# A change to a kernel

A Trainium2 kernel in raw Bass. Each change is traced through the code before it is run; then its result is given, and at the end why.

## The inputs

From the reference program:

~~~python
D_MODEL = 1024
BATCH = 1
SEQ = 512
DEPTH = 1
DEC_BATCH = 1
DEC_SEQ = 512
PAST_LEN = 128
GRID_W = 64
QBLK = 128
D_PLE = 256
EPS = 1e-6
H_A = 4
DH_A = 64
W_A = H_A * 2 * DH_A
H_B = 8
KV_B = 2
REP_B = H_B // KV_B
DH_B = 64
W_B = H_B * DH_B
ROPE_THETA = 10000.0
H_C = 8
DH_C = 64
W_C = H_C * DH_C
NA_ROWS = 8
NA_COLS = 16
T5_BUCKETS = 32
T5_MAX_DIST = 128
IN_SIZES = (
    2 * H_A * DH_A, 2 * H_A * DH_A, W_A, W_A,
    W_B, KV_B * DH_B, KV_B * DH_B, W_B,
    W_C, W_C, W_C, W_C,
    3 * D_MODEL,
)
IN_W = sum(IN_SIZES)
kernel_name = "hybrid_diff_gqa_natten_encoder"
_drawn_inputs = setup_inputs
def setup_inputs(seed: int = 0) -> dict:
    key = jax.random.key(seed)
    ks = jax.random.split(key, 20)
    f32 = jnp.float32
    def nrm(k, shape, scale):
        return jax.random.normal(k, shape, f32) * scale
    return {
        "x_prompt": nrm(ks[0], (BATCH, SEQ, D_MODEL), 1.0),
        "x_sample": nrm(ks[1], (DEC_BATCH, DEC_SEQ, D_MODEL), 1.0),
        "p_prompt": nrm(ks[2], (DEPTH, BATCH, SEQ, D_PLE), 1.0),
        "p_sample": nrm(ks[3], (DEPTH, DEC_BATCH, DEC_SEQ, D_PLE), 1.0),
        "t5_table": nrm(ks[4], (T5_BUCKETS, 2 * H_A), 0.2),
        "pre_norm_g": 1.0 + nrm(ks[5], (DEPTH, D_MODEL), 0.1),
        "w_in": nrm(ks[6], (DEPTH, D_MODEL, IN_W), D_MODEL ** -0.5),
        "lambda_qk": nrm(ks[7], (DEPTH, 4, DH_A), 0.1),
        "subln_g": 1.0 + nrm(ks[8], (DEPTH, 2 * DH_A), 0.1),
        "q_norm_g": 1.0 + nrm(ks[9], (DEPTH, DH_B), 0.1),
        "k_norm_g": 1.0 + nrm(ks[10], (DEPTH, DH_B), 0.1),
        "na_rpb": nrm(ks[11], (DEPTH, H_C, 2 * NA_ROWS - 1, 2 * NA_COLS - 1), 0.2),
        "w_branch_a": nrm(ks[12], (DEPTH, W_A, D_MODEL), W_A ** -0.5),
        "w_branch_b": nrm(ks[13], (DEPTH, W_B, D_MODEL), W_B ** -0.5),
        "w_branch_c": nrm(ks[14], (DEPTH, W_C, D_MODEL), W_C ** -0.5),
        "w_out": nrm(ks[15], (DEPTH, D_MODEL, D_MODEL), D_MODEL ** -0.5),
        "post_norm_g": 1.0 + nrm(ks[16], (DEPTH, D_MODEL), 0.1),
        "w_ple_proj": nrm(ks[17], (DEPTH, D_PLE, D_MODEL), D_PLE ** -0.5),
        "w_ple_gate": nrm(ks[18], (DEPTH, D_MODEL, D_MODEL), D_MODEL ** -0.5),
    }
def setup_inputs(seed=0):
    import zlib
    import numpy as np
    out = dict(_drawn_inputs(seed))
    spreads = {}
    factors = {'q_norm_g': 8.0, 'k_norm_g': 8.0, 'na_rpb': 3.795}
    for name, (base, spread) in spreads.items():
        noise = np.random.default_rng([zlib.crc32(name.encode()), seed]).standard_normal(out[name].shape)
        drawn = base * np.exp(spread * noise) if base else spread * noise
        out[name] = __import__('jax').numpy.asarray(drawn.astype(out[name].dtype))
    for name, factor in factors.items():
        out[name] = (out[name] * factor).astype(out[name].dtype)
    return out
~~~

## The kernel

This version passes the check below. Parts that the changes do not touch are left out, as marked.

~~~python
import concourse.bass as bass
from concourse import mybir
from contextlib import ExitStack
F32 = mybir.dt.float32
F32R = mybir.dt.float32r
ALU = mybir.AluOpType
ACT = mybir.ActivationFunctionType
AX = mybir.AxisListType
P = 128
D = 1024
KC = D // P
TOK = 1024
TILES = TOK // P
GROUPS = 2
SEQ = TOK // GROUPS
QT = SEQ // P
# ... lines 17 to 19 left out
HD = 64
UNITS = 4
# ... lines 22 to 29 left out
SCALE = HD ** -0.5
NEG = -3.0e38
LEAD = 8
TILES_A = UNITS * TILES
TILES_C = UNITS * TILES
BEFORE_C = 2 * UNITS * TILES
# ... lines 36 to 41 stand in the diff
B_N = {("q", 1): 0, ("g", 0): 1, ("g", 1): 2, ("q", 2): 3, ("g", 2): 4, ("q", 3): 5, ("g", 3): 6, ("m", 0): 7,
       ("m", 1): 8}
B_HEAD = [("q", 1, 0, 0, KC)]
# ... lines 45 to 82 stand in the diff
B_ORDER = b_ends(B_HEAD) + [half for T in range(TILES_B) for half in B_ENDS[T]] + b_ends(B_TAIL)
B_SPLITS = {0: [2], 4: [3], TILES + 3: [4], TILES + 7: [5], 2 * TILES + 3: [6], 2 * TILES + 7: [7],
# ... lines 85 to 89 left out
C_BIAS = [0, 2 * P, 2 * P, 5 * P]
C_PARTS = [(1, 2), (0, 3), (0, 2)]
C_FIRST = [0, 2 * P, 5 * P]
# ... lines 93 to 99 left out
N_C = 58
# ... lines 101 to 108 left out
def build_program(nc, w_qkvg_a, w_qg_b, w_qkvg_c, w_gates, w_branch, w_out, w_pg, w_pe,
# ... lines 110 to 112 left out
    with ExitStack() as ctx:
        def sb(name, shape, dt=F32):
            return ctx.enter_context(nc.sbuf_tensor(name, shape, dt))
        def sem(name):
            return ctx.enter_context(nc.semaphore(name))
# ... lines 118 to 127 left out
        v_hi = sb("v_hi", [P, TILES, 3 * HD], F32R)
        v_lo = sb("v_lo", [P, TILES, 3 * HD], F32R)
        vg = sb("vg", [P, TOK])
        pt_hi = sb("pt_hi", [P, 2, QT, SEQ], F32R)
        pt_lo = sb("pt_lo", [P, 2, QT, SEQ], F32R)
# ... lines 133 to 140 left out
        ps = ctx.enter_context(nc.psum_tensor("ps", [P, 8, 512], F32))
# ... lines 142 to 163 left out
        f_turned = sem("t5_bias_in_psum")
# ... lines 165 to 167 left out
        raw_used = sem("raw_bias_spread")
        bias_ready = sem("bias_ready")
        w_in_slot = [sem("stage0_in"), sem("stage1_in")]
        w_hi_done = sem("w_hi_done")
        w_ready = sem("w_split")
        block_done = sem("block_done")
        half_done = sem("half_block_done")
# ... lines 175 to 179 left out
        va_turned = sem("a_v_turned")
        va_hi_done = sem("a_v_hi_done")
        va_ready = sem("a_v_split")
# ... lines 183 to 189 stand in the diff
        x_pow = sem("x_rstd_ready")
        x_scaled = sem("x_scaled")
        x_turned = sem("x_turned")
# ... lines 193 to 199 left out
        v_hi_done = sem("v_hi_done")
# ... lines 201 to 203 left out
        head_pow = sem("head_rstd")
        rotated = sem("rotated")
# ... lines 206 to 212 stand in the diff
        scales_ready = sem("scales_ready")
        scaled = sem("second_half_scaled")
        normed = sem("probs_normed")
        p_turned = sem("probs_turned")
        p0_turned = sem("probs_half0_turned")
        pt0_hi_done = sem("pt_half0_hi_done")
        pt0_ready = sem("pt_half0_split")
# ... lines 220 to 226 stand in the diff
        b_squared = sem("b_q_squared")
        b_var = sem("b_q_variance")
        b_pow = sem("b_q_rstd")
        b_rotated = sem("b_q_rotated")
        b_added = sem("b_q_rope_added")
        b_roped = sem("b_q_rope_done")
        b_back = sem("b_q_turned_back")
        qb_hi_done = sem("b_q_hi_done")
        qb_ready = sem("b_q_split")
        gb_tanh = sem("b_gate_tanh_done")
        gb_ready = sem("b_gate_ready")
        y_sq = sem("y_squared")
        y_ready = sem("y_written")
        ss_done = sem("y_squares_summed")
        ss_saved = sem("y_squares_saved")
        y_pow = sem("y_rstd")
# ... lines 243 to 251 left out
        pool_step = sem("gpsimd_step")
# ... lines 253 to 266 left out
        r_pow = sem("out_rstd")
# ... lines 268 to 279 left out
        banks = lambda b: ps[:, b:b + 2, :].rearrange("p b n -> p (b n)")
# ... lines 281 to 308 left out
        def skewed(base, first, dims):
# ... lines 310 to 317 stand in the diff
            j = T % TILES
# ... lines 319 to 327 left out
        def half_bank(T):
            return 6 + T % 2
# ... lines 330 to 364 left out
            def done(self, eng, instruction):
                instruction.then_inc(self.counter, 1)
                self.n += 1
                eng.wait_ge(self.counter, self.base + self.n)
# ... lines 369 to 376 left out
        def _(sp):
# ... lines 378 to 455 left out
            for i in range(1, UNITS):
                for k in range(2):
                    load_w(N_C + 4 * i + k, k, w_qkvg_c[4 * i + k])
                load_raw_c(i)
                for k in range(2, 4):
                    load_w(N_C + 4 * i + k, k % 2, w_qkvg_c[4 * i + k])
# ... lines 462 to 468 stand in the diff
            for k in range(2):
                load_w(N_OUT + k, k, w_out[EARLY + k])
            sp.wait_ge(out_w_split, LEAD + EARLY)
            sp.dma_start(vg[:, :], post_g.broadcast_to([P, D])).then_inc(g_in, 16)
# ... lines 473 to 498 left out
        def _(pool):
            steps = Steps(pool_step)
# ... lines 501 to 507 stand in the diff
                pool.wait_ge(x_var, LEAD + c + 1)
                inv_sqrt(x_rstd[:, 2 * c:2 * c + 2], x_ss[:, 2 * c:2 * c + 2], x_pow)
# ... lines 510 to 540 left out
            for i in range(UNITS):
# ... lines 542 to 549 left out
                y_rstd(2 * i)
# ... lines 551 to 559 stand in the diff
            split_merge(0, range(0, 1))
            pool.wait_ge(head_var, LEAD + 2)
            inv_sqrt(head_rstd, head_ss, head_pow)
# ... lines 563 to 592 left out
            def spread_bias_c(i, part):
# ... lines 594 to 598 left out
                first = C_FIRST[part]
                for e in range(2):
# ... lines 601 to 606 left out
                    if part == 2:
                        done.then_inc(raw_used, 1)
                    elif e == 1:
                        done.then_inc(bias_ready, 1)
# ... lines 611 to 618 stand in the diff
                spread_bias_c(0, part)
            for n in range(2, 4):
                split_w(N_C + n, n % 2)
# ... lines 622 to 648 left out
            for k in range(KC):
                cols = slice(k * 512, (k + 1) * 512)
                split_w(N_PG[1] + k, k % 2, dst=pg_parts[1][1][:, cols], width=512, hi=pg_parts[1][0][:, cols])
        @block.tensor
# ... lines 653 to 659 stand in the diff
            pe.sem_inc(block_done, LEAD + N_MERGE[0])
            def project_part(slot, bank, k, first, last):
                for part, (w, h) in enumerate([(w_hi, h_hi), (w_hi, h_lo), (w_lo, h_hi)]):
                    for g in range(GROUPS):
# ... lines 664 to 682 left out
            def turn(src, bank, signal):
                for t in range(TILES):
# ... lines 685 to 692 stand in the diff
                q_cols, k_cols = slice(t * P, (t + 1) * P), slice(g * SEQ, (g + 1) * SEQ)
                for part, (q, k) in enumerate([(q_hi, k_hi), (q_hi, k_lo), (q_lo, k_hi)]):
                    for e in range(2):
                        rows = slice(e * HD, (e + 1) * HD)
# ... lines 697 to 814 left out
            def turn_half(src, bank, signal):
                for k in range(QT):
                    done = nc.tensor.transpose(ps[:, bank, k * P:(k + 1) * P], src[:, k * P:(k + 1) * P], ident[:, :])
                done.then_inc(signal, 1)
            def turn_queries(r):
                bank, plain, _, _ = rope_half(r)
                pe.wait_ge(b_plain, LEAD + r + 1)
# ... lines 822 to 843 stand in the diff
                    pe.wait_ge(mg_tanh, LEAD + KC)
                elif name == "q":
                    pe.wait_ge(gb_ready, LEAD + 2 * unit - 2 + g)
                elif name == "g" and g == 0 and unit == 0:
# ... lines 848 to 858 left out
            def project_b(pieces):
                for name, unit, g, first, end in pieces:
# ... lines 861 to 868 left out
                    if end == KC:
                        done.then_inc(bh_done, 1)
            def step_b(T):
# ... lines 872 to 879 stand in the diff
                if t == 7 and T in BACK_AT:
# ... lines 881 to 885 left out
            def score_c(T):
# ... lines 887 to 890 left out
                for part, (q, k) in enumerate([(q_hi, k_hi), (q_hi, k_lo), (q_lo, k_hi)]):
                    for e in range(2):
                        rows = slice(e * HD, (e + 1) * HD)
# ... lines 894 to 904 left out
            def turn_c(T, e):
# ... lines 906 to 915 left out
                done.then_inc(p0_turned if e == 0 else p_turned, 1)
            def turn_values_c(T, c):
                pe.wait_ge(va_plain, LEAD + 2 * UNITS + c + 1)
                for j in range(QT):
# ... lines 920 to 939 stand in the diff
                a = LEAD + 2 * UNITS
# ... lines 941 to 954 left out
            def project_pieces(T, pieces):
                for name, unit, g, bank, k in pieces:
                    if k == 0:
                        start_half_c(T, name, unit, g)
                    slot = 1 if name in ("k", "g", "m1") else 0
                    for part, (w, h) in enumerate([(w_hi, h_hi), (w_hi, h_lo), (w_lo, h_hi)]):
                        done = mm(ps[:, bank, :], w[:, slot, k * P:(k + 1) * P], h[:, k, g * SEQ:(g + 1) * SEQ],
                                  start=k == 0 and part == 0, stop=k == KC - 1 and part == 2)
                    if k == KC - 1:
                        done.then_inc(half_done, 1)
            def step_c(T):
# ... lines 966 to 982 stand in the diff
            def merge_branch(b, f, n, slot):
                if isinstance(f, int) and f == KC - 1:
                    pe.wait_ge(merged, LEAD + b * KC + KC - 2)
                elif branch_bank(f):
# ... lines 987 to 1070 left out
            for T in range(TILES_B):
                project_b(B_TABLE[T][0])
# ... lines 1073 to 1082 stand in the diff
            for n, bank in [(0, 4), (1, 2)]:
                pe.wait_ge(w_ready, LEAD + N_C + n + 1)
# ... lines 1085 to 1092 left out
            for T in range(TILES_C):
# ... lines 1094 to 1103 stand in the diff
                a_hi, a_lo = lhs[c]
                first = isinstance(i, int) and i == 0 and c == 0
                if first:
# ... lines 1107 to 1162 left out
                embed(e)
        @block.scalar
# ... lines 1165 to 1171 stand in the diff
                act.sem_inc(signal, LEAD)
            for signal in (q_hi_done, k_hi_done, v_hi_done):
                act.sem_inc(signal, LEAD + UNITS)
# ... lines 1175 to 1184 left out
            def q_to_hi(u, bank):
                act.wait_ge(scores, LEAD + 8 * u)
                to_hi(q_hi[:, :], bank, SCALE, q_hi_done)
            def values_hi(u, n_turned, bank, b_or_c):
# ... lines 1189 to 1196 stand in the diff
            def square_heads(n_turned, bank, dst):
                act.wait_ge(turned, LEAD + n_turned)
                nc.scalar.activation(dst, banks(bank), ACT.Square).then_inc(squared, 1)
# ... lines 1200 to 1274 left out
            def scale_c(T):
                lo, hi = C_KEYS[T % QT]
                act.wait_ge(scales_ready, LEAD + BEFORE_C + T + 1)
                p1 = s[:, T % 2, 1, 0:(hi - lo) * P]
# ... lines 1279 to 1294 stand in the diff
                cols = slice(g * SEQ, (g + 1) * SEQ)
                src = ps[:, half_bank(T), :]
# ... lines 1297 to 1299 left out
                if name in ("q", "k"):
                    act.wait_ge(scores, LEAD + BEFORE_C + QT * (c - 1))
                    dst, scale, signal = (q_hi, SCALE, qa_hi_done) if name == "q" else (k_hi, 1.0, ka_hi_done)
                    nc.scalar.activation(dst[:, cols], src, ACT.Copy, scale=scale).then_inc(signal, 1)
                elif name == "v":
# ... lines 1305 to 1311 stand in the diff
                act.wait_ge(va_turned, LEAD + 4 * UNITS)
                act.wait_ge(raw_used, LEAD + 8 + 2 * UNITS)
# ... lines 1314 to 1323 left out
            def step_c(T):
                i, t = divmod(T, TILES)
                probs_hi_c(T, 0)
                if t in (1, 2) or t in (5, 6) and i < UNITS - 1:
# ... lines 1328 to 1333 stand in the diff
                if T + 2 < TILES_C:
# ... lines 1335 to 1338 left out
                if T + 2 < TILES_C:
                    scale_c(T + 2)
            def split_y(b, c):
# ... lines 1342 to 1349 stand in the diff
                act.wait_ge(merged, LEAD + b * KC + f - 1)
                nc.scalar.activation(s_row(c), banks(gate_bank(b, c)), ACT.Tanh, scale=0.5).then_inc(mg_tanh, 1)
# ... lines 1352 to 1420 left out
            def exp_b(T):
                act.wait_ge(maxed, LEAD + BEFORE_B + T + 1)
                act.wait_ge(p_turned, LEAD + BEFORE_B + T - 2)
                for e in range(2):
                    done = nc.scalar.activation(slot_b(T, e), ps[:, 2 + 2 * (T % 2) + e, :], ACT.Exp,
                                                bias=stat[:, T % 2, 2 + e:3 + e], accum_out=stat[:, T % 2, 4 + e:5 + e])
                done.then_inc(exped, 1)
            def scale_b(T):
                act.wait_ge(scales_ready, LEAD + BEFORE_B + T + 1)
# ... lines 1430 to 1437 stand in the diff
                cols = slice(g * SEQ, (g + 1) * SEQ)
                act.wait_ge(bh_done, LEAD + B_ORDER.index((name, unit, g)) + 1)
                if name == "q":
                    r = 2 * (unit - 1) + g
# ... lines 1442 to 1448 stand in the diff
                act.wait_ge(b_turned, LEAD + r + 1)
                nc.scalar.activation(side, ps[:, bank, :], ACT.Square).then_inc(b_squared, 1)
            def back_hi(r):
                cols = slice(r % 2 * SEQ, (r % 2 + 1) * SEQ)
# ... lines 1453 to 1456 left out
            def split_b(k):
                if k >= 2:
                    name, unit = [key for key, value in B_N.items() if B_SLOT[value] == B_SLOT[k] and value < k][-1]
                    act.wait_ge(bh_done, LEAD + 1 + max(B_ORDER.index((name, unit, g)) for g in range(GROUPS)))
                n = N_B + k
                split_w(n, B_SLOT[k], n // 2 + 1, free=k >= 2, staged=n % 2)
# ... lines 1463 to 1486 stand in the diff
                    split_b(k)
# ... lines 1488 to 1492 left out
            exp_b(1)
            for T in range(TILES_B):
                step_b(T)
# ... lines 1496 to 1501 stand in the diff
            merge(1)
            split_w(N_C, 0, N_C // 2 + 1)
            split_w(N_C + 1, 1, N_C // 2 + 1)
            act.wait_ge(half_done, LEAD + HALVES_A + 1)
# ... lines 1506 to 1518 left out
            scale_c(1)
# ... lines 1520 to 1525 stand in the diff
            act.sem_inc(mg_tanh, 1)
            merge(2)
            act.wait_ge(block_done, LEAD + N_MERGE[2] + 14)
# ... lines 1529 to 1588 left out
        def _(dve):
            steps = Steps(dve_step)
            sub = lambda out, whole, hi: nc.vector.tensor_tensor(out, whole, f32(hi), ALU.subtract)
            stt = nc.vector.scalar_tensor_tensor
            for signal in (q_ready, k_ready, v_ready):
                dve.sem_inc(signal, LEAD + UNITS)
            for signal in (lam_summed, x_var, x_scaled, h_ready, out_w_split, first_ready,
# ... lines 1596 to 1601 left out
                dve.sem_inc(signal, LEAD)
            def mean_square(ss, n, signal):
                nc.vector.tensor_scalar(ss, ss, 1.0 / n, EPS, ALU.mult, ALU.add).then_inc(signal, 1)
# ... lines 1605 to 1611 stand in the diff
            def q_to_lo(u, bank):
                dve.wait_ge(q_hi_done, LEAD + u + 1)
                stt(out=q_lo[:, :], in0=banks(bank), scalar=SCALE, in1=f32(q_hi[:, :]), op0=ALU.mult,
# ... lines 1615 to 1829 left out
            def probs_lo_c(T, e):
                dve.wait_ge(*[(pt0_hi_done, LEAD + BEFORE_C - TILES_C + T + 1), (pt_hi_done, LEAD + BEFORE_C + T + 1)][e])
                dst, src = turned_c(pt_lo, T, e)
                sub(dst, src, turned_c(pt_hi, T, e)[0]).then_inc(pt0_ready if e == 0 else pt_ready, 1)
            def values_lo_c(T):
# ... lines 1835 to 1842 stand in the diff
                cols = slice(g * SEQ, (g + 1) * SEQ)
                src = ps[:, half_bank(T), :]
# ... lines 1845 to 1848 left out
                elif name == "k":
                    dve.wait_ge(ka_hi_done, LEAD + c + 1)
                    sub(k_lo[:, cols], src, k_hi[:, cols]).then_inc(ka_ready, 1)
                elif name == "g":
# ... lines 1853 to 1871 stand in the diff
                    max_c(T + 2)
# ... lines 1873 to 1928 left out
            def max_b(T):
                dve.wait_ge(scores, LEAD + BEFORE_B + T + 1)
                nc.vector.tensor_reduce(stat[:, T % 2, 2:4], ps[:, 2 + 2 * (T % 2):4 + 2 * (T % 2), :], AX.X, ALU.max,
                                        negate=True).then_inc(maxed, 1)
# ... lines 1933 to 1939 left out
            def probs_lo_b(T, e):
# ... lines 1941 to 1953 stand in the diff
                    dve.wait_ge(gb_tanh, LEAD + 2 * unit + g + 1)
                    stt(out=vg[:, cols], in0=vg[:, cols], scalar=1.0, in1=ps[:, bank_b(name, unit, g), :], op0=ALU.add,
                        op1=ALU.mult).then_inc(gb_ready, 1)
            def rotate_half(r):
                bank, dst, side, heads = rope_half(r)
# ... lines 1959 to 1968 left out
            def back_lo(r):
                cols = slice(r % 2 * SEQ, (r % 2 + 1) * SEQ)
                dve.wait_ge(qb_hi_done, LEAD + r + 1)
                stt(out=q_lo[:, cols], in0=ps[:, 1, :], scalar=SCALE, in1=f32(q_hi[:, cols]),
# ... lines 1973 to 1995 stand in the diff
                for half in B_ENDS[T]:
                    half_lo_b(*half)
            max_b(0)
            max_b(1)
            scales_b(0)
            norm_b(0)
# ... lines 2002 to 2008 stand in the diff
            for g in range(GROUPS):
                dve.wait_ge(qa_hi_done, LEAD + 2 * UNITS + g + 1)
                stt(out=q_lo[:, g * SEQ:(g + 1) * SEQ], in0=ps[:, 4 + g, :], scalar=SCALE,
# ... lines 2012 to 2021 left out
            norm_c(1)
# ... lines 2023 to 2029 stand in the diff
                for k in chunks:
                    dve.wait_ge(out_w_hi_done, LEAD + k + 1)
                    sub(h_lo[:, k, :], out_early[k], h_hi[:, k, :]).then_inc(out_w_split, 1)
# ... lines 2033 to 2173 left out
~~~

## The check

Each version is built for the chip and then run in the instruction-level simulator with its race detector on. The run must end, and the outputs must be finite and agree with the reference within bounds. A version can fail by a data race, a semaphore race, a deadlock, NaN or inf, wrong values, a read of memory that it has not written, or a refusal by the build. The simulator fills memory that was never written with NaN and refuses most reads of bytes that still belong to an earlier tile. The race detector takes semaphore waits and drains, with what follows from them, as order. Queue order serves between TensorE's matmuls and transposes, except in the row-tile case below; on another engine it does not order a compute instruction's write after an earlier compute instruction's read, whatever the distance. It also counts as data races, when nothing orders them, two engines on one PSUM bank and 32-partition quadrant, reads included; two matmuls from different row tiles of one tiling mode into one bank and quadrant; and two Pool instructions in which different Q7 cores both read or both write the same 16 partitions, the cores being counted from each operand's start partition. A wait on an engine's compute instruction covers its earlier compute instructions. Most reads of SBUF or PSUM bytes last written under another tensor's name are refused, padding included.

## Change 1, to the kernel above

~~~diff
--- before.py
+++ after.py
@@ -36,6 +36,7 @@
 HALVES_A = 4 + TILES_A
 BEFORE_B = UNITS * TILES
 TILES_B = UNITS * TILES
+HALF_GROUPS = UNITS * TILES // 2
 B_STAGE = [1, 0, 1, 0, 1, 0, 1, 0]
 B_SLOT = [1, 0, 1, 0, 0, 1, 1, 0, 1]
 B_BLOCK = [0, 1, 3, 2, 5, 4, 6]
@@ -45,38 +46,38 @@
 B_TABLE = {
     0: ([("q", 1, 1, 0, 5)], [("q", 1, 1, 5, KC)], [("g", 0, 0, 0, 2)]),
     1: ([], [("g", 0, 0, 2, 5)], []),
-    2: ([], [("g", 0, 0, 5, KC)], [("g", 0, 1, 0, 2)]),
-    3: ([], [("g", 0, 1, 2, 5)], []),
-    4: ([], [], [("g", 0, 1, 5, KC)]),
-    5: ([], [("g", 1, 0, 0, 3)], []),
-    6: ([], [("g", 1, 0, 3, 5)], [("g", 1, 0, 5, 7)]),
-    7: ([], [("g", 1, 0, 7, KC), ("q", 2, 0, 0, 2)], []),
-    8: ([], [], [("q", 2, 0, 2, 5)]),
-    9: ([], [("q", 2, 0, 5, KC)], []),
-    10: ([], [("q", 2, 1, 0, 3)], [("q", 2, 1, 3, 5)]),
+    2: ([], [], [("g", 0, 0, 5, KC)]),
+    3: ([], [("g", 0, 1, 0, 4)], []),
+    4: ([], [], [("g", 0, 1, 4, KC)]),
+    5: ([], [("g", 1, 0, 0, 4)], []),
+    6: ([], [], [("g", 1, 0, 4, KC)]),
+    7: ([], [("q", 2, 0, 0, 3)], []),
+    8: ([], [], [("q", 2, 0, 3, 6)]),
+    9: ([], [("q", 2, 0, 6, KC), ("q", 2, 1, 0, 1)], []),
+    10: ([], [], [("q", 2, 1, 1, 5)]),
     11: ([], [("q", 2, 1, 5, KC)], []),
-    12: ([], [], [("g", 1, 1, 0, 3)]),
-    13: ([], [("g", 1, 1, 3, 6)], []),
-    14: ([], [("g", 1, 1, 6, KC), ("g", 2, 0, 0, 1)], [("g", 2, 0, 1, 4)]),
-    15: ([], [("g", 2, 0, 4, 7)], [("g", 2, 0, 7, KC)]),
-    16: ([], [], [("q", 3, 0, 0, 3)]),
-    17: ([], [("q", 3, 0, 3, 6)], []),
-    18: ([], [("q", 3, 0, 6, KC), ("q", 3, 1, 0, 1)], [("q", 3, 1, 1, 4)]),
-    19: ([], [("q", 3, 1, 4, 7)], [("q", 3, 1, 7, KC)]),
-    20: ([], [], [("g", 2, 1, 0, 3)]),
-    21: ([], [("g", 2, 1, 3, 6)], []),
-    22: ([], [("g", 2, 1, 6, KC), ("g", 3, 0, 0, 1)], [("g", 3, 0, 1, 4)]),
-    23: ([], [("g", 3, 0, 4, 7)], [("g", 3, 0, 7, KC)]),
-    24: ([], [], [("g", 3, 1, 0, 3)]),
-    25: ([], [("g", 3, 1, 3, 6)], []),
-    26: ([], [("g", 3, 1, 6, KC), ("m", 0, 1, 0, 1)], [("m", 0, 1, 1, 4)]),
-    27: ([], [("m", 0, 1, 4, 7)], []),
-    28: ([], [], [("m", 0, 1, 7, KC), ("m", 0, 0, 0, 2)]),
-    29: ([], [("m", 0, 0, 2, 5)], [("m", 0, 0, 5, KC)]),
-    30: ([], [("m", 1, 0, 0, 3)], [("m", 1, 0, 3, 6)]),
-    31: ([], [("m", 1, 0, 6, KC), ("m", 1, 1, 0, 1)], [("m", 1, 1, 1, 4)]),
+    12: ([], [], [("g", 1, 1, 0, 4)]),
+    13: ([], [("g", 1, 1, 4, KC)], []),
+    14: ([], [], [("g", 2, 0, 0, 4)]),
+    15: ([], [("g", 2, 0, 4, KC)], []),
+    16: ([], [], [("q", 3, 0, 0, 4)]),
+    17: ([], [("q", 3, 0, 4, KC)], []),
+    18: ([], [], [("q", 3, 1, 0, 4)]),
+    19: ([], [("q", 3, 1, 4, KC)], []),
+    20: ([], [], [("g", 2, 1, 0, 4)]),
+    21: ([], [("g", 2, 1, 4, KC)], []),
+    22: ([], [], [("g", 3, 0, 0, 4)]),
+    23: ([], [("g", 3, 0, 4, KC)], []),
+    24: ([], [], [("g", 3, 1, 0, 4)]),
+    25: ([], [("g", 3, 1, 4, KC)], []),
+    26: ([], [], [("m", 0, 1, 0, 4)]),
+    27: ([], [("m", 0, 1, 4, KC)], []),
+    28: ([], [], [("m", 0, 0, 0, 4)]),
+    29: ([], [("m", 0, 0, 4, 7)], [("m", 0, 0, 7, KC), ("m", 1, 0, 0, 2)]),
+    30: ([], [], [("m", 1, 0, 2, 5)]),
+    31: ([], [("m", 1, 0, 5, KC)], [("m", 1, 1, 0, 3)]),
 }
-B_TAIL = [("m", 1, 1, 4, KC)]
+B_TAIL = [("m", 1, 1, 3, KC)]
 def b_ends(pieces):
     return [(name, unit, g) for name, unit, g, _, end in pieces if end == KC]
 B_ENDS = {T: [half for part in B_TABLE[T] for half in b_ends(part)] for T in range(TILES_B)}
@@ -183,7 +184,6 @@
         ga_tanh = sem("a_gate_tanh_done")
         ga_ready = sem("a_gate_ready")
         first_plain = sem("first_b_plain_saved")
-        pt_zeroed = sem("pt_corner_zeroed")
         m0_tanh = sem("first_merge_gate_tanh")
         x_sq = sem("x_squared")
         x_var = sem("x_variance")
@@ -206,7 +206,6 @@
         roped = sem("rope_done")
         rope_turned = sem("rope_turned")
         rope_in = sem("rope_tables_in")
-        v_zeroed = sem("v_zeroed")
         scores = sem("scores_done")
         maxed = sem("max_ready")
         exped = sem("exp_done")
@@ -220,7 +219,7 @@
         pt_hi_done = sem("pt_hi_done")
         pt_ready = sem("pt_split")
         mixed = sem("values_mixed")
-        mixed_first = sem("first_map_values_mixed")
+        minor_saved = sem("minor_parts_saved")
         bh_done = sem("b_half_block_done")
         b_plain = sem("b_q_plain_saved")
         b_turned = sem("b_q_turned")
@@ -310,8 +309,17 @@
             return bass.AP(tensor=base.tensor, offset=base.offset + first, ap=dims)
         def branch_bank(f):
             return 0 if isinstance(f, int) and f == KC - 2 else 2
-        def head_columns(v):
-            return v[:, :, :].rearrange("p t (a d) -> p t a d", a=3)[:, :, 0:3:2, :]
+        def head_hi(e, tiles):
+            return [v_hi, v_lo][e][:, tiles, e * HD:(e + 1) * HD]
+        def head_lo(e, tiles):
+            return [v_hi, v_lo][e][:, tiles, (1 - e) * HD:(2 - e) * HD]
+        def packed(e, tile):
+            return [v_hi, v_lo][e][:, tile, 0:P]
+        def half_columns(h):
+            first = h // 2 % GROUPS * SEQ + h % 2 * 2 * P
+            return slice(first, first + 2 * P)
+        def out_part(e, rows):
+            return ps[rows * HD:(rows + 1) * HD, 1, e * 2 * P:(e + 1) * 2 * P]
         def by_head(ap, tiles=TILES):
             return ap.rearrange("p (t a d) -> p t a d", t=tiles, a=2)
         def turned_a(pt, T):
@@ -462,7 +470,7 @@
             load_merge_start(2)
             load_merge_rest(2)
             sp.wait_ge(y_split, LEAD + 3 * UNITS)
-            sp.wait_ge(y_ready, LEAD + 6 * UNITS)
+            sp.wait_ge(y_ready, LEAD + 2 * UNITS + 2 * HALF_GROUPS)
             sp.wait_ge(maxed, LEAD + 24 * UNITS)
             for k in range(EARLY):
                 sp.dma_start(out_early[k], w_out[k]).then_inc(out_w_in[k], 16)
@@ -501,7 +509,7 @@
             def inv_sqrt(dst, src, signal):
                 n = src.shape[-1]
                 nc.gpsimd.tensor_tensor(dst, src, neg_half.broadcast_to([P, n]), ALU.pow).then_inc(signal, 1)
-            for signal in (raw_used, bias_ready, x_pow, head_pow, y_pow, r_pow, b_pow, b_added, b_roped, v_zeroed, w_ready, pool_step):
+            for signal in (raw_used, bias_ready, x_pow, head_pow, y_pow, r_pow, b_pow, b_added, b_roped, w_ready, pool_step):
                 pool.sem_inc(signal, LEAD)
             steps.done(pool, nc.gpsimd.memset(neg_half, -0.5))
             for c in range(TILES // 2):
@@ -551,9 +559,6 @@
                 split_w(n + 3, 1)
             pool.wait_ge(head_var, LEAD + 1)
             inv_sqrt(head_rstd, head_ss, head_pow)
-            pool.wait_ge(mixed, LEAD + 2 * UNITS)
-            nc.gpsimd.memset(f32(v_hi[:, :, HD:2 * HD]), 0.0)
-            nc.gpsimd.memset(f32(v_lo[:, :, HD:2 * HD]), 0.0).then_inc(v_zeroed, 1)
             y_rstd(2 * UNITS - 1)
             split_w(N_MERGE[0] + 1, 0)
             split_w(N_MERGE[0] + 2, 1, width=512)
@@ -611,8 +616,6 @@
                 if part == 2:
                     pool.wait_ge(raw_used, LEAD + 8 + 2 * (i + 1))
                     pool.sem_inc(bias_ready, 1)
-            pool.wait_ge(block_done, LEAD + N_C)
-            nc.gpsimd.memset(f32(pt_hi[:, 0, 1, 3 * P:QT * P]), 0.0).then_inc(pt_zeroed, 1)
             for n in range(2):
                 split_w(N_C + n, n)
             for part in range(3):
@@ -653,7 +656,7 @@
         def _(pe):
             mm = nc.tensor.matmul
             last = UNITS - 1
-            for signal in (f_turned, x_turned, half_done, va_turned, rope_turned, bh_done, mixed_first, b_turned, b_back, scores, p_turned, p0_turned, mixed,
+            for signal in (f_turned, x_turned, half_done, va_turned, rope_turned, bh_done, b_turned, b_back, scores, p_turned, p0_turned, mixed,
                            ss_done, spread, r_done, x2_turned, pe_done):
                 pe.sem_inc(signal, LEAD)
             pe.sem_inc(turned, LEAD + UNITS)
@@ -685,8 +688,6 @@
                     done = nc.tensor.transpose(banks(bank)[:, t * P:(t + 1) * P], src[:, t * P:(t + 1) * P],
                                                ident[:, :])
                 done.then_inc(signal, 1)
-            def outputs_taken(u):
-                pe.wait_ge(y_ready, LEAD + 2 * u)
             def score_a(T):
                 t = T % TILES
                 g = t // QT
@@ -822,22 +823,22 @@
                 turn_half(plain, bank, b_turned)
             def turn_back(r):
                 pe.wait_ge(b_roped, LEAD + r + 1)
-                pe.wait_ge(y_ready, LEAD + 2 * UNITS + r // 2 * 2 + 1)
+                pe.wait_ge(y_ready, LEAD + 2 * UNITS + 4 * (r // 2) + 2 + r % 2)
                 pe.wait_ge(qb_ready, LEAD + r)
                 turn_half(rope_half(r)[1], 1, b_back)
-            def mix_b(c):
-                g = c % GROUPS
-                pe.wait_ge(pt_ready, LEAD + BEFORE_B + QT * (c + 1))
-                pe.wait_ge(pt0_ready, LEAD + QT * (c + 1))
-                pe.wait_ge(y_ready, LEAD + 2 * UNITS + c)
-                pe.wait_ge(qb_ready, LEAD + min(c + c % 2, 2 * (UNITS - 1)))
+            def mix_b(h):
+                g = h // 2 % GROUPS
+                pe.wait_ge(pt_ready, LEAD + BEFORE_B + 2 * h + 2)
+                pe.wait_ge(pt0_ready, LEAD + 2 * h + 2)
+                pe.wait_ge(y_ready, LEAD + 2 * UNITS + h)
+                pe.wait_ge(qb_ready, LEAD + min(h // 4 * 2 + max(h % 4 - 1, 0), 2 * (UNITS - 1)))
+                cols = slice(h % 2 * 2 * P, (h % 2 + 1) * 2 * P)
                 for e in range(2):
-                    todo = [(k, v, p) for k in range(QT)
-                            for v, p in ((v_hi, pt_hi), (v_hi, pt_lo), (v_lo, pt_hi))]
-                    for n, (k, v, p) in enumerate(todo):
-                        done = mm(ps[:, 1, :], v[:, g * QT + k, e * HD:e * HD + P], p[:, e, k, :],
-                                  start=e == 0 and n == 0, stop=e == 1 and n == len(todo) - 1)
-                    done.then_inc(mixed_first if e == 0 else mixed, 1)
+                    todo = [(k, p) for k in range(QT) for p in (pt_hi, pt_lo)]
+                    for n, (k, p) in enumerate(todo):
+                        done = mm(ps[:, 1, e * 2 * P:(e + 1) * 2 * P], packed(e, g * QT + k), p[:, e, k, cols],
+                                  start=n == 0, stop=n == len(todo) - 1)
+                done.then_inc(mixed, 1)
             def start_half_b(name, unit, g):
                 pe.wait_ge(w_ready, LEAD + N_B + B_N[name, unit] + 1)
                 if name == "q" and unit == 1:
@@ -872,8 +873,8 @@
                 i, t = divmod(T, TILES)
                 _, between, behind = B_TABLE[T]
                 turn_b(T, 0)
-                if t == 4 or t == 0 and i > 0:
-                    mix_b(2 * i if t == 4 else 2 * i - 1)
+                if T % 2 == 0 and T > 0:
+                    mix_b(T // 2 - 1)
                 project_b(between)
                 if T in ROPE_AT:
                     turn_queries(ROPE_AT[T])
@@ -920,20 +921,21 @@
                     done = nc.tensor.transpose(ps[:, half_bank(T), j * P:(j + 1) * P],
                                                v_plain_c[:, j * P:(j + 1) * P], ident[:, :])
                 done.then_inc(va_turned, 1)
-            def mix_c(c):
+            def mix_c(h):
+                c = h // 2
                 g = c % GROUPS
-                pe.wait_ge(pt_ready, LEAD + BEFORE_C + QT * (c + 1))
-                pe.wait_ge(pt0_ready, LEAD + BEFORE_C - TILES_C + QT * (c + 1))
+                pe.wait_ge(pt_ready, LEAD + BEFORE_C + 2 * h + 2)
+                pe.wait_ge(pt0_ready, LEAD + BEFORE_C - TILES_C + 2 * h + 2)
                 pe.wait_ge(va_ready, LEAD + 2 * UNITS + c + 1)
-                pe.wait_ge(y_ready, LEAD + 4 * UNITS + c)
-                if c == 0:
-                    pe.wait_ge(pt_zeroed, 1)
-                todo = [(0, 1, 0, QT, v_hi, pt_hi), (0, 1, 0, 3, v_hi, pt_lo), (0, 1, 0, 3, v_lo, pt_hi)]
-                todo += [(e, k, q0, q1, v, p) for e in range(2) for k, q0, q1 in [(1, 0, 3), (2, 1, 4), (0, 0, 2), (3, 2, 4)]
-                         if (e, k) != (0, 1) for v, p in ((v_hi, pt_hi), (v_hi, pt_lo), (v_lo, pt_hi))]
-                for n, (e, k, q0, q1, v, p) in enumerate(todo):
-                    done = mm(ps[:, 1, q0 * P:q1 * P], v[:, g * QT + k, e * HD:e * HD + P],
-                              p[:, e, k, q0 * P:q1 * P], start=n == 0, stop=n == len(todo) - 1)
+                pe.wait_ge(y_ready, LEAD + 2 * UNITS + HALF_GROUPS + h)
+                for e in range(2):
+                    todo = [(k, q0, q1, p) for k, q0, q1 in [[(0, 0, 2), (1, 0, 2), (2, 1, 2)],
+                                                             [(2, 2, 4), (3, 2, 4), (1, 2, 3)]][h % 2]
+                            for p in (pt_hi, pt_lo)]
+                    for n, (k, q0, q1, p) in enumerate(todo):
+                        first = e * 2 * P + (q0 - h % 2 * 2) * P
+                        done = mm(ps[:, 1, first:first + (q1 - q0) * P], packed(e, g * QT + k),
+                                  p[:, e, k, q0 * P:q1 * P], start=n == 0, stop=n == len(todo) - 1)
                 done.then_inc(mixed, 1)
             def start_half_c(T, name, unit, g):
                 i, t = divmod(T, TILES)
@@ -966,17 +968,18 @@
                 i, t = divmod(T, TILES)
                 pieces = pieces_c(T)
                 project_pieces(T, pieces[:1])
+                middle = 2 if T % 2 == 0 and T > 0 else len(pieces) // 2
                 if T >= 0:
-                    if t == 4 or t == 0 and i > 0:
-                        mix_c(2 * i if t == 4 else 2 * i - 1)
                     turn_c(T, 0)
-                project_pieces(T, pieces[1:len(pieces) // 2])
+                if T % 2 == 0 and T > 0:
+                    mix_c(T // 2 - 1)
+                project_pieces(T, pieces[1:middle])
                 name, unit, g = half_of_c(T - 1)
                 if name == "v":
                     turn_values_c(T - 1, 2 * unit + g)
                 if T >= 0:
                     turn_c(T, 1)
-                project_pieces(T, pieces[len(pieces) // 2:])
+                project_pieces(T, pieces[middle:])
             def merge_gate(b, f, n, slot, c):
                 pe.wait_ge(mg_tanh, LEAD + b * KC + f - 1)
                 project(n, slot, gate_bank(b, c))
@@ -1073,10 +1076,10 @@
                 if T % 2 == 0 and T + 2 < TILES_B:
                     score_pair_b(T + 2)
                 step_b(T)
-            mix_b(2 * UNITS - 1)
+            mix_b(HALF_GROUPS - 1)
             project_b(B_TAIL)
             pe.sem_inc(block_done, N_MERGE[1] + 2 - N_B)
-            outputs_taken(2 * UNITS)
+            pe.wait_ge(y_ready, LEAD + 2 * UNITS + HALF_GROUPS)
             merge_branch(1, 0, N_MERGE[1] + 2, 0)
             merge_rest(1)
             pe.wait_ge(mg_tanh, LEAD + 2 * KC)
@@ -1094,10 +1097,10 @@
                 if T % 2 == 0 and T + 2 < TILES_C:
                     score_pair_c(T + 2)
                 step_c(T)
-            mix_c(2 * UNITS - 1)
+            mix_c(HALF_GROUPS - 1)
             project_pieces(TILES_C, pieces_c(TILES_C))
             pe.sem_inc(block_done, N_MERGE[2] + 2 - N_C)
-            outputs_taken(3 * UNITS)
+            pe.wait_ge(y_ready, LEAD + 2 * UNITS + 2 * HALF_GROUPS)
             merge_branch(2, 0, N_MERGE[2] + 2, 0)
             merge_rest(2)
             def out_tile(i, c):
@@ -1165,7 +1168,7 @@
         def _(act):
             for signal in (f_saved, x_sq, h_hi_done, out_w_hi_done, first_hi_done, lam_exped, w_hi_done,
                            qa_hi_done, ka_hi_done, va_plain, va_hi_done, ga_tanh, first_plain, m0_tanh,
-                           b_plain, b_squared, qb_hi_done, gb_tanh,
+                           b_plain, b_squared, qb_hi_done, gb_tanh, minor_saved,
                            squared, exped, scaled, pt_hi_done, pt0_hi_done, y_sq,
                            y_hi_done, mg_tanh,
                            mt_hi_done, r_sq, x2_hi_done, p_hi_done, e_tanh):
@@ -1189,8 +1192,9 @@
                 act.wait_ge(turned, LEAD + n_turned)
                 act.wait_ge(mixed, LEAD + 2 * u)
                 if b_or_c:
-                    act.wait_ge(v_zeroed, LEAD + 1)
-                    nc.scalar.copy(head_columns(v_hi), by_head(banks(bank))).then_inc(v_hi_done, 1)
+                    for e in range(2):
+                        done = nc.scalar.copy(head_hi(e, slice(0, TILES)), by_head(banks(bank))[:, :, e, :])
+                    done.then_inc(v_hi_done, 1)
                 else:
                     nc.scalar.copy(v_hi[:, :, 0:P], banks(bank).rearrange("p (t c) -> p t c", t=TILES)) \
                         .then_inc(v_hi_done, 1)
@@ -1279,16 +1283,23 @@
                 nc.scalar.mul(p1, p1, stat[:, T % 2, 7:8]).then_inc(scaled, 1)
             def probs_hi_c(T, e):
                 act.wait_ge(*[(p0_turned, LEAD + BEFORE_C - TILES_C + T + 1), (p_turned, LEAD + BEFORE_C + T + 1)][e])
-                if T % QT == 0:
-                    act.wait_ge(mixed, LEAD + 4 * UNITS + T // QT)
+                if T >= QT:
+                    act.wait_ge(mixed, LEAD + 2 * UNITS + HALF_GROUPS + T // 2 - 1)
                 nc.scalar.copy(*turned_c(pt_hi, T, e)).then_inc(pt0_hi_done if e == 0 else pt_hi_done, 1)
             def values_hi_c(T):
                 _, unit, g = half_of_c(T)
                 c = 2 * unit + g
                 act.wait_ge(va_turned, LEAD + 2 * UNITS + c + 1)
-                act.wait_ge(mixed, LEAD + 4 * UNITS + max(c - 1, 0))
-                nc.scalar.copy(head_columns(v_hi[:, g * QT:(g + 1) * QT, :]), by_head(ps[:, half_bank(T), :], QT)) \
-                    .then_inc(va_hi_done, 1)
+                act.wait_ge(mixed, LEAD + 2 * UNITS + HALF_GROUPS + 2 * max(c - 1, 0))
+                for e in range(2):
+                    done = nc.scalar.copy(head_hi(e, slice(g * QT, (g + 1) * QT)), by_head(ps[:, half_bank(T), :], QT)[:, :, e, :])
+                done.then_inc(va_hi_done, 1)
+            def save_minor(phase, h):
+                part = y[:, h // 4, half_columns(h)]
+                act.wait_ge(mixed, LEAD + 2 * UNITS + (phase - 1) * HALF_GROUPS + h + 1)
+                for e in range(2):
+                    done = nc.scalar.copy(part[e * HD:(e + 1) * HD], out_part(e, 1 - e))
+                done.then_inc(minor_saved, 1)
             def half_out_c(T):
                 name, unit, g = half_of_c(T)
                 a, c = LEAD + 2 * UNITS, 2 * unit + g
@@ -1305,7 +1316,7 @@
                     act.wait_ge(va_turned, a + c)
                     nc.scalar.copy(v_plain_c, src).then_inc(va_plain, 1)
                 else:
-                    act.wait_ge(y_ready, LEAD + 4 * UNITS + max(c - 1, 0))
+                    act.wait_ge(y_ready, LEAD + 2 * UNITS + HALF_GROUPS + 2 * max(c - 1, 0))
                     nc.scalar.activation(vg[:, cols], src, ACT.Tanh, scale=0.5).then_inc(ga_tanh, 1)
             def m0_out(g):
                 act.wait_ge(half_done, LEAD + HALVES_A + 5 + TILES_C - 6 + g)
@@ -1328,6 +1339,8 @@
                     split_c(N_C + 4 * i + 4 + [1, 2, 5, 6].index(t))
                 if T == TILES_C - 2:
                     split_c(N_MERGE[2] + 2)
+                if T % 2 == 0 and T > 0:
+                    save_minor(2, T // 2 - 1)
                 probs_hi_c(T, 1)
                 if half_of_c(T - 1)[0] == "v":
                     values_hi_c(T - 1)
@@ -1342,8 +1355,8 @@
                 if b == 0:
                     act.wait_ge(y_normed, LEAD + 2 * (c + 1))
                 else:
-                    act.wait_ge(y_ready, LEAD + 8 * b + 2 * (c + 1))
-                act.wait_ge(mixed, LEAD + 8 * (b + 1))
+                    act.wait_ge(y_ready, LEAD + 2 * UNITS + (b - 1) * HALF_GROUPS + 4 * (c + 1))
+                act.wait_ge(mixed, LEAD + 2 * UNITS + b * HALF_GROUPS)
                 nc.scalar.copy(y_hi[:, c * TOK:(c + 1) * TOK], y[:, c, :]).then_inc(y_hi_done, 1)
             def merge_tanh(b, f, n, c):
                 act.wait_ge(block_done, LEAD + n + 1)
@@ -1430,8 +1443,8 @@
                 nc.scalar.mul(slot_b(T, 1), slot_b(T, 1), stat[:, T % 2, 7:8]).then_inc(scaled, 1)
             def probs_hi_b(T, e):
                 act.wait_ge(*[(p0_turned, LEAD + T + 1), (p_turned, LEAD + BEFORE_B + T + 1)][e])
-                if T % QT == 0:
-                    act.wait_ge(*[(mixed_first, LEAD + T // QT), (mixed, LEAD + 2 * UNITS + T // QT)][e])
+                if T >= QT:
+                    act.wait_ge(mixed, LEAD + 2 * UNITS + T // 2 - 1)
                 nc.scalar.copy(*turned_b(pt_hi, T, e)).then_inc(pt0_hi_done if e == 0 else pt_hi_done, 1)
             def half_out_b(name, unit, g):
                 src = ps[:, bank_b(name, unit, g), :]
@@ -1442,7 +1455,7 @@
                     act.wait_ge(b_back, LEAD + max(r - 1, 0))
                     nc.scalar.copy(rope_buf[:, cols], src).then_inc(b_plain, 1)
                 elif name == "g":
-                    act.wait_ge(y_ready, LEAD + 2 * UNITS + max(2 * unit + g - 1, 0))
+                    act.wait_ge(y_ready, LEAD + 2 * UNITS + 2 * max(2 * unit + g - 1, 0))
                     nc.scalar.activation(vg[:, cols], src, ACT.Tanh, scale=0.5).then_inc(gb_tanh, 1)
             def square_half(r):
                 bank, _, side, _ = rope_half(r)
@@ -1463,24 +1476,24 @@
             def step_b(T):
                 if T - 1 in BACK_AT and BACK_AT[T - 1] % 2 == 0:
                     back_hi(BACK_AT[T - 1])
-                if T % QT == 0 and T + 2 < TILES_B:
-                    exp_b(T + 2)
                 probs_hi_b(T, 0)
-                if T % QT == 3 and T + 2 < TILES_B:
-                    exp_b(T + 2)
+                if T % 2:
+                    if T + 2 < TILES_B:
+                        exp_b(T + 2)
                 elif T + 1 < TILES_B:
                     scale_b(T + 1)
+                if T % 2 == 0 and T > 0:
+                    save_minor(1, T // 2 - 1)
                 probs_hi_b(T, 1)
-                if T % QT == 3 and T + 2 < TILES_B:
-                    scale_b(T + 1)
                 if T in BACK_AT and BACK_AT[T] % 2:
                     back_hi(BACK_AT[T])
-                if T % QT == 0 and T + 3 < TILES_B:
-                    exp_b(T + 3)
                 if T in ROPE_AT:
                     square_half(ROPE_AT[T])
-                if T % QT == 2 and T + 2 < TILES_B:
-                    exp_b(T + 2)
+                if T % 2 == 0:
+                    if T + 2 < TILES_B:
+                        exp_b(T + 2)
+                elif T + 1 < TILES_B:
+                    scale_b(T + 1)
                 for half in B_ENDS[T]:
                     half_out_b(*half)
                 for k in B_SPLITS.get(T, []):
@@ -1496,6 +1509,7 @@
             act.wait_ge(bh_done, LEAD + len(B_ORDER) - 2)
             split_w(N_MERGE[1] + 2, 0, N_MERGE[1] // 2 + 2, width=512, free=True)
             nc.scalar.activation(s_row(0), banks(gate_bank(1, 0)), ACT.Tanh, scale=0.5).then_inc(mg_tanh, 1)
+            save_minor(1, HALF_GROUPS - 1)
             for c in range(UNITS):
                 split_y(1, c)
             act.wait_ge(bh_done, LEAD + len(B_ORDER))
@@ -1520,6 +1534,7 @@
             half_out_c(-1)
             for T in range(TILES_C):
                 step_c(T)
+            save_minor(2, HALF_GROUPS - 1)
             for c in range(UNITS):
                 split_y(2, c)
             act.wait_ge(half_done, LEAD + HALVES_A + 5 + TILES_C - 3)
@@ -1605,7 +1620,8 @@
             def values_lo(v_count, bank, b_or_c):
                 dve.wait_ge(v_hi_done, LEAD + v_count + 1)
                 if b_or_c:
-                    done = sub(head_columns(v_lo), by_head(banks(bank)), head_columns(v_hi))
+                    for e in range(2):
+                        done = sub(head_lo(e, slice(0, TILES)), by_head(banks(bank))[:, :, e, :], head_hi(e, slice(0, TILES)))
                 else:
                     done = sub(v_lo[:, :, 0:P], banks(bank).rearrange("p (t c) -> p t c", t=TILES), v_hi[:, :, 0:P])
                 done.then_inc(v_ready, 1)
@@ -1835,8 +1851,9 @@
                 _, unit, g = half_of_c(T)
                 dve.wait_ge(va_hi_done, LEAD + 2 * UNITS + 2 * unit + g + 1)
                 part = slice(g * QT, (g + 1) * QT)
-                sub(head_columns(v_lo[:, part, :]), by_head(ps[:, half_bank(T), :], QT), head_columns(v_hi[:, part, :])) \
-                    .then_inc(va_ready, 1)
+                for e in range(2):
+                    done = sub(head_lo(e, part), by_head(ps[:, half_bank(T), :], QT)[:, :, e, :], head_hi(e, part))
+                done.then_inc(va_ready, 1)
             def half_lo_c(T):
                 name, unit, g = half_of_c(T)
                 c = 2 * UNITS + 2 * unit + g
@@ -1853,19 +1870,22 @@
                     dve.wait_ge(ga_tanh, LEAD + c + 1)
                     stt(out=vg[:, cols], in0=vg[:, cols], scalar=1.0, in1=src, op0=ALU.add, op1=ALU.mult) \
                         .then_inc(ga_ready, 1)
-            def take_y_c(c):
-                i, g = divmod(c, GROUPS)
-                cols = slice(g * SEQ, (g + 1) * SEQ)
-                dve.wait_ge(mixed, LEAD + 4 * UNITS + c + 1)
-                dve.wait_ge(ga_ready, LEAD + 2 * UNITS + c + 1)
-                stt(out=y[:, i, cols], in0=ps[:, 1, :], scalar=0.5, in1=vg[:, cols], op0=ALU.mult,
-                    op1=ALU.mult).then_inc(y_ready, 1)
+            def take_y(phase, h):
+                c, cols = h // 2, half_columns(h)
+                part = y[:, h // 4, cols]
+                dve.wait_ge(minor_saved, LEAD + (phase - 1) * HALF_GROUPS + h + 1)
+                for e in range(2):
+                    rows = slice(e * HD, (e + 1) * HD)
+                    done = nc.vector.tensor_tensor(part[rows], part[rows], out_part(e, e), ALU.add)
+                steps.done(dve, done)
+                dve.wait_ge(*[(gb_ready, LEAD + c + 1), (ga_ready, LEAD + 2 * UNITS + c + 1)][phase - 1])
+                stt(out=part, in0=part, scalar=0.5, in1=vg[:, cols], op0=ALU.mult, op1=ALU.mult).then_inc(y_ready, 1)
             def step_c(T):
                 i, t = divmod(T, TILES)
-                if t == 4 or t == 0 and i:
-                    take_y_c(2 * i if t == 4 else 2 * i - 1)
                 probs_lo_c(T, 0)
                 probs_lo_c(T, 1)
+                if T % 2 == 0 and T > 0:
+                    take_y(2, T // 2 - 1)
                 if half_of_c(T - 1)[0] == "v":
                     values_lo_c(T - 1)
                 if T + 2 < TILES_C:
@@ -1941,13 +1961,6 @@
                 dve.wait_ge(*[(pt0_hi_done, LEAD + T + 1), (pt_hi_done, LEAD + BEFORE_B + T + 1)][e])
                 dst, src = turned_b(pt_lo, T, e)
                 sub(dst, src, turned_b(pt_hi, T, e)[0]).then_inc(pt0_ready if e == 0 else pt_ready, 1)
-            def take_y_b(c):
-                i, g = divmod(c, GROUPS)
-                cols = slice(g * SEQ, (g + 1) * SEQ)
-                dve.wait_ge(mixed, LEAD + 2 * UNITS + c + 1)
-                dve.wait_ge(gb_ready, LEAD + c + 1)
-                stt(out=y[:, i, cols], in0=ps[:, 1, :], scalar=0.5, in1=vg[:, cols], op0=ALU.mult,
-                    op1=ALU.mult).then_inc(y_ready, 1)
             def half_lo_b(name, unit, g):
                 if name == "g":
                     cols = slice(g * SEQ, (g + 1) * SEQ)
@@ -1973,23 +1986,20 @@
                     op0=ALU.mult, op1=ALU.subtract).then_inc(qb_ready, 1)
             def step_b(T):
                 i, t = divmod(T, TILES)
-                if T % QT == 0 and T + 2 < TILES_B:
-                    max_b(T + 2)
-                    max_b(T + 3)
                 probs_lo_b(T, 0)
                 if T + 1 < TILES_B:
                     scales_b(T + 1)
                     norm_b(T + 1)
-                if T % QT == 2 and T + 2 < TILES_B:
+                if T % 2 == 0 and T + 2 < TILES_B:
                     max_b(T + 2)
-                if t == 4 or t == 0 and i:
-                    take_y_b(2 * i if t == 4 else 2 * i - 1)
                 if T - 1 in BACK_AT and BACK_AT[T - 1] % 2 == 0:
                     back_lo(BACK_AT[T - 1])
                 probs_lo_b(T, 1)
                 if T in BACK_AT and BACK_AT[T] % 2:
                     back_lo(BACK_AT[T])
-                if T % QT == 2 and T + 3 < TILES_B:
+                if T % 2 == 0 and T > 0:
+                    take_y(1, T // 2 - 1)
+                if T % 2 == 0 and T + 3 < TILES_B:
                     max_b(T + 3)
                 if T in ROPE_AT:
                     rotate_half(ROPE_AT[T])
@@ -2002,7 +2012,7 @@
             rotate_half(0)
             for T in range(TILES_B):
                 step_b(T)
-            take_y_b(2 * UNITS - 1)
+            take_y(1, HALF_GROUPS - 1)
             for c in range(UNITS):
                 split_y(1, c)
             merge(1)
@@ -2023,7 +2033,7 @@
             half_lo_c(-1)
             for T in range(TILES_C):
                 step_c(T)
-            take_y_c(2 * UNITS - 1)
+            take_y(2, HALF_GROUPS - 1)
             for c in range(UNITS):
                 split_y(2, c)
             def out_w_lo(chunks):
~~~

### Trace

1. The hunks in order:
- Constants: `HALF_GROUPS` = 4*8//2 = 16. `B_TABLE` is rewritten from trip 2 on, and so are `B_TAIL` and the values of `B_ENDS`.
- Semaphores: `pt_zeroed`, `v_zeroed` and `mixed_first` go; `minor_saved` comes.
- Views: `head_columns` goes. `head_hi`, `head_lo`, `packed`, `half_columns` and `out_part` come, over `v_hi`, `v_lo` and PSUM bank 1.
- SP: the final `y_ready` wait becomes LEAD+8+32.
- Pool: the memsets of `v_hi`, `v_lo` and the `pt_hi` corner go.
- PE: `mix_b` and `mix_c` run per half group h (two tiles) into bank 1, 256 columns per head. `turn_back` has new counts, and `outputs_taken` becomes direct waits.
- ACT: the value copies are split per head. `save_minor` is new. `probs_hi_*` waits change, and `exp_b`/`scale_b` are reordered.
- DVE: the value subtractions are split per head. `take_y(phase, h)` replaces `take_y_b` and `take_y_c`. The `max_b` order changes.

2. Is the packed layout right? `head_hi(0)` is `v_hi` columns 0:64 and `head_lo(0)` is `v_hi` 64:128. `head_hi(1)` is `v_lo` 64:128 and `head_lo(1)` is `v_lo` 0:64. `packed(e, tile)` takes columns 0:128 of the matching buffer. So for e=0 output rows 0:64 hold the hi part and 64:128 the lo part, and for e=1 it is reversed. `save_minor` copies `out_part(e, 1 - e)` into `part[e*HD:(e+1)*HD]`, and `take_y` adds `out_part(e, e)` on the same rows. The sum is (hi+lo)(p_hi+p_lo), so the numbers are right. Columns 64:128, which the memsets zeroed, now hold values, so losing the zero memsets costs nothing.

3. Do the two groups in bank 1 damage each other? Each e has `start=n == 0` on its own 256 columns. The second start clears the bits of the whole bank but not the data, as the Trainium skill's PSUM page states, and the e=0 group has already ended. In `mix_c` with h even, k=0 covers q 0..2 first, then k=1, then k=2 on q 1..2. With h odd, k=2 covers q 2..4 first. Every column is overwritten before it is added to, and the corner that used to be zeroed is no longer read.

4. Reuse of `pt_hi`: tile T overwrites tile T-4, whose mix is h = T//2-2. The wait is `mixed` LEAD+8+T//2-1, which is exactly that one. For B tiles 0..3 the old e=0 wait was `mixed_first` LEAD+0, already trivial, and `values_hi` waits on `mixed` earlier on ACT. For C tiles 0..3, `save_minor(1, HALF_GROUPS - 1)` has waited for LEAD+24. `values_hi_c` waits for 2*(c-1) half groups, which covers both halves of group c-2.

5. Bank 1 between engines: `mix_b(h)` waits for `y_ready` LEAD+8+h, and `take_y` waits for `minor_saved`, so PE, ACT and DVE take turns. The ACT copies and the DVE additions have a single PSUM input each. The copies move rows between partition halves 0 and 64. The Trainium skill gives no rule that forbids an output starting on another quadrant.

6. Statistics and slots under the new ACT order. On even T: `scale_b(T + 1)`, then `exp_b(T + 2)`. On odd T: `exp_b(T + 2)`, then `scale_b(T + 1)`. For T=1, `exp_b(3)` needs `maxed` 4, given by `max_b(3)` at the end of DVE trip 0. It overwrites `stat[1]`, whose reader `scales_b(1)` was awaited by `scale_b(1)` on trip 0. For T=2, `scale_b(3)` needs `scales_b(3)`, which depends on `exp_b(3)` from trip 1. This order advances.

7. `turn_back(r)` counts: r=0 waits for two half groups taken and r=1 for three. `mix_b(2)` wants `qb_ready` 1 and `mix_b(3)` wants 2. Mixes are issued at T=2h+2, so r=0 fits between T=4 and T=6, and r=1 between 6 and 8. `BACK_AT` is left out. The printed `t == 7` branch for r=1 finds `take_y(1, 2)` on DVE trip 6, so it is satisfied.

8. Do the gates arrive before the new, earlier `take_y`? The old `take_y_b(0)` ran at t=4. The new one runs `if T % 2 == 0 and T > 0: take_y(1, T // 2 - 1)`, so trip T=2 runs `take_y(1, 0)` with c=0. After the additions it executes `dve.wait_ge(*[(gb_ready, LEAD + c + 1), ...][phase - 1])`, that is, `gb_ready` ≥ LEAD+1.

9. Who raises `gb_ready` to LEAD+1? Only `half_lo_b` for name "g": `op1=ALU.mult).then_inc(gb_ready, 1)`, also on DVE. It is called from `for half in B_ENDS[T]: half_lo_b(*half)`, the last lines of DVE `step_b`.
- `B_ENDS[0]` holds only ("q",1,1), and `B_ENDS[1]` is empty, since piece (g,0,0,2,5) does not end at KC.
- `B_ENDS[2]` holds ("g",0,0), from `2: ([], [], [("g", 0, 0, 5, KC)])`.
- `B_HEAD` ends only ("q",1,0).

So the first gate half is finished by DVE at the end of trip 2, after `take_y(1, 0)` of that trip.

10. Could a pre-increment save it? PE waits `gb_ready` LEAD+2*unit-2+g before a q half. That is LEAD+2 for q(2,0), whose bank needs g(0,1), the second gate half, finished, so the count starts at LEAD with no gate half included. `half_lo_b` likewise pairs `gb_tanh` LEAD+2*unit+g+1 with one increment. The list seeding `gb_ready` is left out, but these consumers match a seed of exactly LEAD. DVE therefore stands at a wait that only its own later instruction can satisfy, whatever the schedule.

11. Do the other trips share it? c=1 is first taken at T=6, with g(0,1) ended at 4. c=2 is taken at T=10, ended at 6. c=3 at T=14, ended at 13. c=4 at T=18, ended at 15. c=5 at T=22, ended at 21. c=6 at T=26, ended at 23. c=7 at T=30, ended at 25. Only the first one collides. The C phase depends on `half_of_c`, which is left out, and is reached later.

12. Weighing: layout, accumulation bits, buffer reuse and bank turns close by printed lines. The fault met first is in B trip 2, where DVE waits on `gb_ready` LEAD+1 ahead of its own `half_lo_b("g", 0, 0)`. PE then starves on a later `pt0_ready` count and ACT on a later `maxed` count. No race or wrong value is seen ahead of it. The forecast is a deadlock.

Verdict before the run: it deadlocks (chance of passing: 5 in 100).

### Result

The version deadlocked.

~~~text
DeadlockException: Deadlock detected!
simulate(): machine quiescent with 52 timeline(s) still parked — deadlock:
  core 0 I-11069: parked on SemWait { wait: SyncWait { sync_type: semaphore, id: 179, ant_name: Some("b_gate_ready"), wait_mode: sem_ge_imm, wait_value: Some(9), wait_reg: None }, receive_overhead_ns: 7 }
  core 0 I-178: parked on SemWait { wait: SyncWait { sync_type: semaphore, id: 116, ant_name: Some("w_split"), wait_mode: sem_ge_imm, wait_value: Some(47), wait_reg: None }, receive_overhead_ns: 0 }
  core 0 I-3318: parked on SemWait { wait: SyncWait { sync_type: semaphore, id: 161, ant_name: Some("pt_half0_split"), wait_mode: sem_ge_imm, wait_value: Some(12), wait_reg: None }, receive_overhead_ns: 29 }
[cut]
~~~

## Trying a fix

Steps 9 and 10 found it: `b_gate_ready` wait 9 is LEAD + 1 in `take_y(1, 0)`; `pt_half0_split` wait 12 is `mix_b(1)`, starved behind it. The message is cut. A repair must finish half ("g", 0, 0) in trip 1; only `B_TABLE` places it on every engine.

~~~diff
--- before.py
+++ after.py
@@ -46,6 +46,6 @@
 B_TABLE = {
     0: ([("q", 1, 1, 0, 5)], [("q", 1, 1, 5, KC)], [("g", 0, 0, 0, 2)]),
-    1: ([], [("g", 0, 0, 2, 5)], []),
-    2: ([], [], [("g", 0, 0, 5, KC)]),
+    1: ([], [("g", 0, 0, 2, 5)], [("g", 0, 0, 5, KC)]),
+    2: ([], [], []),
     3: ([], [("g", 0, 1, 0, 4)], []),
     4: ([], [], [("g", 0, 1, 4, KC)]),
~~~

`B_ENDS[1]` now holds ("g", 0, 0), so ACT and DVE finish that gate half at the end of trip 1, before `take_y(1, 0)` in trip 2. `B_ORDER` and every count stay the same, and the later gate halves already end before their takes. The risks are a bank or rope turn in the left-out lines and a fault hidden later, in `BACK_AT` or in phase C, whose gates likely arrive in time. Chance of passing: 77 in 100.

The patched version passed the check.

The pass confirms that half ("g", 0, 0), ended in trip 1, frees the wait; the patched version was not run on a chip. The patch cures the fault and keeps every piece, giving up only its trip-2 placement. "A repair must finish half ("g", 0, 0) in trip 1" is too strong: `take_y(1, 0)` needs only to follow `half_lo_b` on DVE, so its place in DVE `step_b` could be mended instead. Nor is `pt_half0_split` wait 12 shown to be `mix_b(1)`: its first wait is `pt_ready` ≥ LEAD + BEFORE_B + 4, also unmet, since DVE had split only tiles 0 to 2. The number says only that something waits for the first half of tile 3, which DVE would split in trip 3; the lines of `turn_b`, which runs before `mix_b(1)`, are left out. The forecast guessed at left-out lines for banks, `BACK_AT` and phase C.

## Why change 1 failed

One engine runs one instruction stream with a blocking `wait_ge`, so an increment that the same stream gives later can never satisfy the wait. The rule comes from the code; the Trainium skill's page on hangs names unsatisfiable semaphore waits as a cause. In the kernel before the change, `take_y_b(0)` ran at t=4, two trips after that gate half ended. A chip would hang too (not run).

The trace in hindsight. Steps 8 to 10 decided it. Recounted, step 11 holds: c=1 to 7 are taken at 6, 10, 14, 18, 22, 26, 30, with gates ended at 4, 6, 13, 15, 21, 23, 25. Step 10 took the seed of `gb_ready` as LEAD from its consumers, since the list is left out; the runs bear it out: the wait for 9 stayed parked with no gate half finished, so the seed is at most 8, and in the patched version one gate half before that wait is enough, so it is at least 8. Step 4 leaned on an unprinted `values_hi` call, step 7 on `BACK_AT`, and step 11 left the C phase to `half_of_c`. The patched version's pass settles these for the check, along with the copies across partition halves of step 5; for the chip it settles nothing.

To carry over. When a change moves a consumer earlier or its producer later, tabulate both trips for each index. Where both are in one engine's stream and no other increment can serve the wait, the producer must come first: in an earlier trip, or at an earlier place in the body of the same trip.
